# A change to a kernel

A Trainium2 kernel in Tile. Each change is traced through the code before it is run; then its result is given, and at the end why.

## The inputs

From the reference program:

~~~python
D_MODEL = 1024
BATCH = 1
SEQ = 512
DEPTH = 1
GRID_W = 64
CTX_LEN = 256
HEAD_DIM = 64
ATTN_Q_HEADS = 8
ATTN_KV_HEADS = 2
ATTN_GROUP = ATTN_Q_HEADS // ATTN_KV_HEADS
WINDOW = 128
ATTN_BLOCK = 128
ROPE_BASE = 10000.0
DN_HEADS = 8
DN_HEAD_DIM = 64
CONV_W = 3
CHUNK = 64
N_DIR = 2
D_FF = 4 * D_MODEL
EPS = 1e-6
NEG_INF = -1e30
ATTN_WIDTH = ATTN_Q_HEADS * HEAD_DIM
KV_WIDTH = ATTN_KV_HEADS * HEAD_DIM
DN_WIDTH = DN_HEADS * DN_HEAD_DIM
IN_SPLITS = (ATTN_WIDTH, KV_WIDTH, KV_WIDTH, DN_WIDTH, DN_WIDTH, DN_WIDTH, DN_WIDTH,
             N_DIR * DN_HEADS, N_DIR * DN_HEADS, D_MODEL, D_MODEL)
IN_WIDTH = 4 * DN_WIDTH + ATTN_WIDTH + 2 * KV_WIDTH + 2 * N_DIR * DN_HEADS + 2 * D_MODEL
DEPTH_2 = 2
POOL_WIDTH = 512
POOL_WINDOWS = (2, 4, 8, 16)
POOL_GROUPS = len(POOL_WINDOWS)
POOL_GC = POOL_WIDTH // POOL_GROUPS
N_HEADS = 4
V_DIM = 2 * HEAD_DIM
QK_WIDTH = N_HEADS * 2 * HEAD_DIM
ATTN_WIDTH_2 = N_HEADS * V_DIM
MIX_WIDTH = POOL_WIDTH + ATTN_WIDTH_2
def setup_inputs(seed=0):
    out = dict(first_inputs(seed))
    for name, value in second_inputs(seed + 1).items():
        if name != "x":
            out[name + "_2"] = value
    return out
def setup_inputs(seed=0):
    import zlib
    import numpy as np
    out = dict(_drawn_inputs(seed))
    spreads = {}
    factors = {'ctx': 3.89,
     'g_norm1': 2.672,
     'q_norm_g': 8.0,
     'k_norm_g': 8.0,
     'attn_sink': 8.0,
     'dn_norm_g': 5.29,
     'g_mix_2': 7.854,
     'g_mlp_2': 4.124,
     'lam_q2_2': 5.594,
     'g_subln_2': 22.165}
    for name, (base, spread) in spreads.items():
        noise = np.random.default_rng([zlib.crc32(name.encode()), seed]).standard_normal(out[name].shape)
        drawn = base * np.exp(spread * noise) if base else spread * noise
        out[name] = __import__('jax').numpy.asarray(drawn.astype(out[name].dtype))
    for name, factor in factors.items():
        out[name] = (out[name] * factor).astype(out[name].dtype)
    return out
~~~

## The kernel

This version passes the check below. Parts that the changes do not touch are left out, as marked.

~~~python
import math
from contextlib import ExitStack
import numpy as np
import concourse.bass as bass
from concourse import mybir
from concourse.masks import make_identity
F32 = mybir.dt.float32
F32R = mybir.dt.float32r
AF = mybir.ActivationFunctionType
ALU = mybir.AluOpType
AX = mybir.AxisListType
PSUM = bass.MemoryType.PSUM
DRAM = bass.MemoryType.DRAM
P = 128
D = 1024
S = 512
L = 256
KT = D // P
# ... lines 19 to 22 left out
CH = 64
# ... lines 24 to 40 left out
    same = part // CH == free // CH
# ... lines 42 to 58 left out
    row = np.repeat(np.arange(S // GRID_W), GRID_W).astype(np.float32)
# ... lines 60 to 69 left out
class Trunk:
    def __init__(self, ctx, tc, I, out):
        self.ctx, self.tc, self.nc, self.I, self.out = ctx, tc, tc.nc, I, out
        self.n = 0
        self.rr = 0
        self.latest = None
# ... lines 76 to 78 left out
    def T(self, pool, shape, tag, dt=F32, bufs=None):
        self.n += 1
        kw = {} if bufs is None else {"bufs": bufs}
        return pool.tile(list(shape), dt, tag=tag, name=f"{tag}_{self.n}", **kw)
    def pool(self, name, bufs=1, space=None, side=None, ctx=None):
# ... lines 84 to 100 left out
    def setup(self):
        nc, I = self.nc, self.I
# ... lines 103 to 120 left out
        self.v.update(c=v[:, 0:8], cc=v[:, 8:16], b_ada=v[:, 16:64], g1=v[:, 64:72], g2=v[:, 72:80],
                      conv=v[:, 80:116])
    def setup2(self):
        I = self.I
# ... lines 125 to 132 left out
    def vectors(self, r0, n):
        nc = self.nc
        with ExitStack() as c:
            st = self.T(self.pool("vb", side="right", ctx=c), (P, P), "vs")
            nc.sync.dma_start(out=st[:n, :], in_=self.I["vec"][r0:r0 + n, :])
            ps = self.psum()
            nc.tensor.transpose(ps[:, :n], st[:n, :], self.ident[:n, :n])
# ... lines 140 to 142 left out
    def silu_pair(self, pool, c, cc):
        nc = self.nc
        s = self.T(pool, (P, KT, 62), "silu%d" % self.n)
        nc.vector.memset(s, 0.0)
        for j, v in enumerate((c, cc)):
            t = self.T(pool, (P, KT), "sgt%d" % self.n)
# ... lines 149 to 178 stand in the diff
        ps = self.psum()
        for b in range(4):
            nc.tensor.matmul(ps[:, 32 * b:32 * b + 32], res[:, b * P:(b + 1) * P],
                             self.cst[:, C_SEL:C_SEL + 32], start=True, stop=True)
        self.ada_out(ps[:, 0:128].rearrange("p (b n j) -> p n b j", b=4, j=2)[:, 0:nb], bias, mod, n0, n1)
    def ada_beside(self, pool, sT, w, bias, mod, n0, n1):
        nc = self.nc
        nb = n1 - n0
        parts = [(i, k) for i in range(nb) for k in range(KT)]
        loaded = {}
        def fetch(x):
            if x < len(parts) and x not in loaded:
                i, k = parts[x]
                loaded[x] = self.T(pool, (P, 512), "wada")
                nc.sync.dma_start(out=loaded[x], in_=w[P * k:P * k + P, (n0 + i) * 512:(n0 + i + 1) * 512])
        sums = self.T(pool, (P, nb, 2, 16), "asum", bufs=1)
        for x, (i, k) in enumerate(parts):
            for y in range(3):
                fetch(x + y)
            wt = loaded.pop(x)
            if k == 0:
                acc = [self.T(pool, (P, 512), f"aacc{j}", bufs=1) for j in range(2)]
            for j in range(2):
                c = sT[:, k, 30 + j:31 + j]
                if k == 0:
                    with self.tc.issue_after(self.latest.ins):
                        nc.vector.tensor_scalar(acc[j], wt, c, None, ALU.mult)
                else:
                    nc.vector.scalar_tensor_tensor(acc[j], wt, c, acc[j], ALU.mult, ALU.add)
                if k == KT - 1:
                    turned = self.T(pool, (P, 512), "wada")
                    nc.vector.transpose(out=turned, in_=acc[j])
                    nc.vector.tensor_reduce(sums[:, i, j, :], turned.rearrange("p (c r) -> p c r", r=32), AX.X, ALU.add)
            if k % 4 == 3:
                yield
        ps = self.psum()
        for q in range(4):
            nc.tensor.matmul(ps[32 * q:32 * q + 32, 0:8 * nb], self.cst[:, C_SEL:C_SEL + 32],
                             sums.rearrange("p n j (b q) -> p (n j) b q", q=4)[:, :, :, q], start=True, stop=True)
        self.ada_out(ps[:, 0:8 * nb].rearrange("p (n j b) -> p n b j", j=2, b=4), bias, mod, n0, n1)
    def ada_out(self, ps, bias, mod, n0, n1):
        nb = n1 - n0
        sl = slice(4 * n0, 4 * n1)
        self.nc.vector.tensor_tensor(
            mod[:, sl, :].rearrange("p (n b) j -> p n b j", b=4),
            ps,
            bias[:, sl].rearrange("p (n b) -> p n b", b=4).unsqueeze(3).to_broadcast([P, nb, 4, 2]), ALU.add)
    def scale_of(self, mod, unit, g, tag):
        a = self.T(self.const, (P, KT, 2), tag)
# ... lines 228 to 230 left out
    def square(self, pool, n, k):
        nc = self.nc
        x, T = self.res[n]
# ... lines 234 to 236 left out
        else:
            sq = self.T(pool, (P, 512), "nsq")[:, :T]
# ... lines 239 to 243 left out
        acc, rb, T = self.acc[n], self.rb[n], self.res[n][1]
        nt = T // P
        ps = self.psum()
# ... lines 247 to 258 left out
        ps = self.psum()
# ... lines 260 to 262 left out
    def norm_mod(self, pool, n, a, b, hi, lo, bufs=None):
        nc = self.nc
        x, T = self.res[n]
# ... lines 266 to 300 left out
    def side_by_side(*gens):
        live = [[0, max(n, 1), g] for g, n in gens if g is not None]
        while live:
            x = min(live, key=lambda y: (y[0] + 0.5) / y[1])
            try:
                next(x[2])
                x[0] += 1
            except StopIteration:
                live.remove(x)
                continue
            yield
# ... lines 312 to 322 left out
    def behind(self, gen, marks):
        end = object()
        while True:
            with ExitStack() as c:
                if len(marks) > 1:
                    c.enter_context(self.tc.issue_after(marks[-2].ins))
                if next(gen, end) is end:
                    return
            yield
    @staticmethod
    def seq(*gens):
        for x in gens:
            yield from x
    def weave(self, *gens):
        self.run_all(self.side_by_side(*gens))
# ... lines 338 to 341 left out
    def plan_w(self, *ws):
        for w in ws:
            W = self.wW * D // w.shape[0]
            for c0 in range(0, w.shape[1], W):
                self.plan.append([w[:, c0:c0 + W], None])
    def fetch_w(self):
        if self.plan and self.plan[0][1] is None:
            st, hi, lo = (self.T(self.wst, (P, KT, self.wW), n, dt, bufs)
                          for n, dt, bufs in (("wst", F32, self.wbufs), ("whi", F32R, 2), ("wlo", F32R, 2)))
            src = self.plan[0][0]
            W = src.shape[1]
            st, hi, lo = (t.rearrange("p k n -> p (k n)").rearrange("p (k n) -> p k n", n=W) for t in (st, hi, lo))
# ... lines 354 to 366 left out
    def mm3(self, ps, lhs, rhs, kts, first=True, last=True):
        self.run_all(self.mm3_steps(ps, lhs, rhs, kts, first, last))
    def mm3_steps(self, ps, lhs, rhs, kts, first=True, last=True):
# ... lines 370 to 378 left out
        hi, lo = w
        name, mh, ml, T = mov
        k0, kts = ks
        kw = 0 if hi.shape[1] == kts else k0
        ps = self.psum()
# ... lines 384 to 396 left out
    def by_stream(self, b, movs, consume, beside, after=None):
# ... lines 398 to 407 left out
        hi, lo = pairs["x"]
# ... lines 409 to 425 left out
    def block1(self):
        nc, I, v = self.nc, self.I, self.v
        b1 = ExitStack()
        keep = self.pool("b1keep", ctx=b1)
        self.mod = self.T(self.const, (P, 48, 2), "mod0")
        w_ada = I["w_ada"][0]
# ... lines 432 to 437 left out
        hc = [self.T(hcpool, (P, KT, L), f"hc{i}", F32R) for i in "hl"]
# ... lines 439 to 442 left out
        st, whi, wlo = (self.T(self.wst, (P, KT, 288), n, dt)
                        for n, dt in (("wst", F32), ("whi", F32R), ("wlo", F32R)))
        with ExitStack() as c:
            early = self.pool("st_tok", side="right", ctx=c)
            wada = self.pool("st_ada", 4, side="right", ctx=c)
# ... lines 448 to 450 left out
            def load(n):
# ... lines 452 to 454 left out
            sT = self.silu_pair(big, v["c"], v["cc"])
            mods = self.ada(wada, sT, w_ada, v["b_ada"], self.mod, 0, 4)
            self.res, self.rb = {}, {}
            def turned(n, tok, nt):
# ... lines 459 to 463 left out
                for t in range(nt):
                    sq = self.T(small, (P, D), "tsq")
# ... lines 466 to 502 left out
        sT = self.silu_pair(keep, v["c"], v["cc"])
# ... lines 504 to 513 left out
        def conv(which, base, ev):
            def f(m, name, ps):
# ... lines 516 to 523 left out
                sg = self.T(ev, (P, S), "csg")[:, :T]
# ... lines 525 to 527 left out
            def tokens(m, sg, T, t0, nt):
                pt = self.psum()[:, :T]
# ... lines 530 to 534 left out
                else:
                    sq = self.T(ev, (P, S), "cy")[:, :T]
# ... lines 537 to 567 left out
        for m in range(2):
            self.run_all(self.fm_tile(w, m * P, (0, KT), cm, keys, m))
        self.run_all(self.tm_block(whi, wlo, 288, x_st, 0, keep_akv))
        w0.close()
        self.weave((self.seq(*[self.fm_tile(w, m * P, (0, KT), xm, keys, m) for m in range(2)],
# ... lines 573 to 580 left out
        def rest():
            yield from self.dense_fm_steps(0, 2, [xm], conv("q", 0, ev))
            yield from self.dense_fm_steps(0, 2, [xm], gate(szd))
            yield from self.dense_fm_steps(0, 4, [xm], gate(sgd_["sga"]))
            yield from self.dense_fm_steps(0, 4, [xm], gate(sgd_["sgd"]))
# ... lines 586 to 589 left out
        yA = [self.T(ya, (P, 4, S), f"yA{i}", F32R) for i in "hl"]
        with ExitStack() as c:
            kv, units = self.window_attention(c, akv, aq, yA)
            self.weave((self.take(rest, 39), 39), (self.seq(kv, units), 130))
# ... lines 594 to 601 left out
        def attn_half():
            with ExitStack() as c:
                pool = self.pool("ah", 1, side="right", ctx=c)
                two = self.pool("ah2", 2, side="right", ctx=c)
                st = None
                for m in range(KT + 1):
                    now = st
                    if m < KT:
                        st, ga = self.T(pool, (P, 4, P), "wst"), self.T(two, (P, S), "ga")
                        nc.sync.dma_start(out=st, in_=I["w_br_attn"][0][:, m * P:(m + 1) * P].rearrange(
                            "(kt p) n -> p kt n", p=P))
# ... lines 613 to 619 stand in the diff
                    if now:
                        n, g, hi_, lo_ = now
                        ps = self.psum()
                        yield from self.mm3_steps(ps, (lambda k: hi_[:, k, :], lambda k: lo_[:, k, :]),
                                                  (lambda k: yA[0][:, k, :], lambda k: yA[1][:, k, :]), 4)
                        nc.vector.tensor_tensor(g, ps, g, ALU.mult)
# ... lines 626 to 633 stand in the diff
            yD.extend(self.T(yp, (P, 4, S), f"yD{i}", F32R) for i in "hl")
            yD.append([self.T(yp, (P, 4, P), "sz", bufs=2) for i in range(2)])
            yield
        oacc = self.delta(tokd, (rest, 33), fill, others, szd, yD)
        b1.close()
        self.merge(yD[:2], sgd_, xd, yAs)
# ... lines 640 to 645 left out
    def delta_gates(self, pool, one, akv):
        nc, I = self.nc, self.I
        dl = self.dl = {}
# ... lines 649 to 652 left out
        dl["mask"] = self.T(pool, (P, 2, CH), "gmask")
# ... lines 654 to 656 left out
        nc.scalar.dma_start(out=dl["mask"].rearrange("p d i -> p (d i)"), in_=I["cst"][:, C_MSK:C_CF])
        sh = [P, 6, 16]
        sh4 = [P, 6, 2, 8]
        be = dl["be"] = self.T(pool, sh4, "gbe")
# ... lines 661 to 664 left out
        nc.vector.tensor_tensor(x, ab[:, :, 0:16], dtb.unsqueeze(1).to_broadcast(sh), ALU.add)
# ... lines 666 to 670 left out
        nc.vector.tensor_scalar(u, e, 1.0, None, ALU.add)
        ln = self.T(one, sh, "gln")
        nc.scalar.activation(ln, u, AF.Ln)
        nc.vector.tensor_scalar(u, u, -1.0, None, ALU.add)
# ... lines 675 to 681 left out
        nc.vector.tensor_tensor(ln, ln, z, ALU.add)
        nc.vector.scalar_tensor_tensor(ln, x, 0.0, ln, ALU.max, ALU.add)
# ... lines 684 to 689 left out
        ps = self.psum()
# ... lines 691 to 700 left out
        egs = dl["egs"] = self.T(pool, [P, 2, 2, 6, 4], "gegs")
        for e in range(2):
            sl = slice(64 * e, 64 * e + 64)
# ... lines 704 to 714 left out
        for i, src in enumerate((G, be, eG)):
            pt = self.psum()
# ... lines 717 to 724 left out
    def delta(self, tokd, early, free, late, szd, yD):
        nc = self.nc
        ident, dl = self.ident, self.dl
# ... lines 728 to 730 left out
        one = self.pool("d1", 1, ctx=ds)
# ... lines 732 to 734 left out
        M = [self.T(one, [P, 32, CH], f"M{g}") for g in range(3)]
        X, rec = {}, {}
        half = [slice(CH * c, CH * c + CH) for c in range(2)]
        def prep(t, pool, pool2, loaded={}):
            lat = t >= 2
            def fetch(t):
                if t in loaded:
# ... lines 742 to 746 left out
                qt = qd = None
                if t >= 2:
                    qt = self.T(pool2, [P, 512], "qtok")
                    nc.sync.dma_start(out=qt, in_=tokd["q"][t])
                for c in range(2):
                    nc.sync.dma_start(out=Gb[half[c]].rearrange("p d h t -> p (d h t)"),
                                      in_=dl["rows"][0, c, 16 * t:16 * t + 16, :].rearrange("a b -> (a b)")
                                      .partition_broadcast(CH))
                    nc.sync.dma_start(out=bb[half[c]].rearrange("p h t -> p (h t)"),
                                      in_=dl["rows"][1, c, 16 * t:16 * t + 8, :].rearrange("a b -> (a b)")
                                      .partition_broadcast(CH))
                if t >= 2:
                    qd = self.T(rp, [P, 8, P], "qd")
                    for e in range(2):
                        nc.sync.dma_start(out=qd[half[e]], in_=dl["erows"][16 * t + e:16 * t + 16:2, :]
                                          .partition_broadcast(CH))
                loaded[t] = Gb, bb, kt, qt, qd
            fetch(t)
            Gb, bb, kt, qt, qd = loaded[t]
# ... lines 766 to 768 left out
            nc.vector.tensor_tensor(Gb, Gb, dl["G"][:, t].unsqueeze(3).to_broadcast([P, 2, 8, CH]), ALU.subtract)
            kT = self.T(pool, [P, 4, P], "kTd")
            qT = self.T(pool, [P, 4, P], "qTd") if lat else None
            for src, dst in ((kt, kT), (qt, qT)):
                if src is None:
                    continue
                pt = self.psum(True)
# ... lines 776 to 781 stand in the diff
            yield
            ps = [self.psum(True) for _ in range(2)]
            for e in range(2):
                for i, x in enumerate((kT, qT) if lat else (kT,)):
                    for r in range(4):
                        for c in range(2):
                            cs = slice(256 * i + r * CH, 256 * i + r * CH + CH)
                            nc.tensor.matmul(ps[e][half[c], cs], kT[half[e], r, half[c]], x[half[e], r, half[c]],
                                             start=True, stop=True)
                yield
            for d in range(2):
                s = self.step_of(t, d)
                m = M[s // 2][:, 16 * (s % 2) + 8 * d:16 * (s % 2) + 8 * d + 8]
                for e in range(2):
# ... lines 796 to 802 stand in the diff
                for e in range(2):
# ... lines 804 to 821 stand in the diff
            for j in range(31):
                n, w = 31 - j, j + 1
                t = tmp[:, 0:n * w].rearrange("a (r c) -> a r c", c=w)
                nc.vector.tensor_tensor(t, Lw[:, j + 1:, j:j + 1].to_broadcast([P, n, w]),
# ... lines 826 to 849 stand in the diff
                    nc.scalar.activation(Pm[s1], ps[s1], AF.Copy, scale=-1.0)
                yield
                po = self.psum(True)
# ... lines 853 to 866 stand in the diff
            def fetch(s):
                if s > 5 or (s, d) in loads:
                    return
                t = self.tile_of(s, d)
                k, v, kb = (self.T(pool, [P, 8, CH], f"{n}{d}", bufs=2) for n in ("kc", "vc", "kb"))
# ... lines 872 to 878 stand in the diff
                t, k, v, kb = loads[s, d]
                lat = s >= 2
                p0 = 16 * (s % 2) + 8 * d
                WT = self.T(pool, [P, 4, P], f"WT{d}")
                for c in range(2):
                    ps = self.psum(True)
                    for h in range(8):
                        nc.tensor.matmul(ps[half[h % 2], h // 2 * CH:h // 2 * CH + CH], kb[half[c], h, :],
                                         O[half[c], p0 + h, :], start=True, stop=True)
                    nc.scalar.activation(WT[:, :, half[c]], ps[:, 0:256].rearrange("p (r t) -> p r t", t=CH), AF.Copy)
                yield
                fetch(s + 1)
                U = self.T(pd, (P, 512), "u")
                u = self.T(pool, [P, 8, CH], f"u{d}")
                for h in range(8):
                    for c in range(2):
                        self.latest = nc.tensor.matmul(
                            U[half[c], h * CH:(h + 1) * CH], O[half[c], p0 + h, :], v[half[c], h, :],
                                         start=h == 0, stop=h == 7 and s == 0 and c == d)
                yield
                states = []
                for i, c in enumerate((0, 1) if d == 0 else (1, 0)):
                    hc = half[c]
                    S0 = St.get(d)
# ... lines 903 to 918 stand in the diff
                        for h in range(8):
                            self.latest = nc.tensor.matmul(
                                ps[half[h % 2], h // 2 * CH:(h // 2 + 1) * CH], k[hc, h, :], u[hc, h, :],
# ... lines 922 to 943 stand in the diff
                        nc.vector.tensor_tensor(oacc[:, t - 2], oacc[:, t - 2], ps, ALU.add)
                        yield from output(t - 2, d)
                yield
# ... lines 947 to 957 stand in the diff
            r = self.T(one, (P, 8), f"dr{i}")
            nc.vector.tensor_reduce(r, sq, AX.X, ALU.add)
            nc.vector.tensor_scalar(r, r, 1.0 / 64, EPS, ALU.mult, ALU.add)
            nc.gpsimd.tensor_tensor(r, r, self.mh[:, :8], ALU.pow)
            nc.vector.tensor_tensor(sq, o8, r.unsqueeze(2).to_broadcast([P, 8, CH]), ALU.mult)
            yield
            ps = self.psum(True)
            for k in range(4):
                nc.tensor.transpose(ps[:, k * P:(k + 1) * P], sq[:, 2 * k:2 * k + 2, :].rearrange("p a t -> p (a t)"),
# ... lines 967 to 969 left out
            nc.scalar.activation(yD[0][:, :, cs], y, AF.Copy)
            nc.vector.tensor_tensor(yD[1][:, :, cs], y, yD[0][:, :, cs].bitcast(F32), ALU.subtract)
            yield
        seq = self.seq
        with ExitStack() as c:
            s1 = self.pool("d3", 1, ctx=c)
            s2 = self.pool("d4", 2, ctx=c)
            preps = [prep(t, s1, s2) for t in TILES]
# ... lines 978 to 1003 stand in the diff
    def head_rms(self, pool, src, H, tag):
        nc = self.nc
        sq = self.T(pool, (P, H, 64), tag + "sq")
        nc.scalar.activation(sq, src, AF.Square)
        r = self.T(pool, (P, H), tag + "r")
        nc.vector.tensor_reduce(r, sq, AX.X, ALU.add)
        nc.vector.tensor_scalar(r, r, 1.0 / 64, EPS, ALU.mult, ALU.add)
        nc.gpsimd.tensor_tensor(r, r, self.mh[:, :H], ALU.pow)
        return r
    def rope(self, pool, dst, src, H, C, Sn, blk, tag):
        nc = self.nc
        nb = 64 // (2 * blk)
        nc.vector.tensor_tensor(dst, src, C.unsqueeze(1).to_broadcast([P, H, 64]), ALU.mult)
        t2 = self.T(pool, (P, H, 64), tag + "sq")
        for b in range(nb):
            o = b * 2 * blk
            for a, z in ((o, o + blk), (o + blk, o)):
                nc.gpsimd.tensor_tensor(t2[:, :, a:a + blk], src[:, :, z:z + blk],
                                        Sn[:, a:a + blk].unsqueeze(1).to_broadcast([P, H, blk]), ALU.mult)
        nc.vector.tensor_tensor(dst, dst, t2, ALU.add)
    def window_attention(self, ctx, akv, aq, yA):
        nc, I = self.nc, self.I
        one = self.pool("wa1", 1, side="right", ctx=ctx)
        two = self.pool("wa2", 2, side="right", ctx=ctx)
# ... lines 1028 to 1033 left out
        tabs = {n: (self.T(one, (P, 4, 64), "C" + n), self.T(one, (P, 4, 64), "S" + n)) for n in "qk"}
# ... lines 1035 to 1041 left out
        def kv():
            nc.scalar.activation(mR, self.cst[:, C_WP:C_WP + 2 * P].rearrange("p (a b) -> p a b", b=P), AF.Copy)
            nc.vector.tensor_scalar(nsink, sink, -1.0, None, ALU.mult)
            for n in "kq":
                (C, Sn), g = tabs[n], gs[n]
                nc.vector.tensor_tensor(C, rp[:, 0], g.unsqueeze(1).to_broadcast([P, 4, 64]), ALU.mult)
                for o in (0, 32):
                    for a, z in ((o, o + 16), (o + 16, o)):
                        nc.vector.tensor_tensor(Sn[:, :, a:a + 16], rp[:, 1, :, a:a + 16],
                                                g[:, z:z + 16].unsqueeze(1).to_broadcast([P, 4, 16]), ALU.mult)
# ... lines 1052 to 1111 left out
        def front(u):
# ... lines 1113 to 1115 left out
            W = nl * P + 256
# ... lines 1117 to 1147 left out
        def back(u):
            n, g, kb, Pt = u["n"], u["g"], u["kb"], u["Pt"]
            po = self.psum(True)
            late = []
            def pv(i, key, ph, pl):
# ... lines 1153 to 1155 left out
            for i, (key, o) in enumerate(kb):
                pt = self.psum(True)
# ... lines 1158 to 1169 left out
            for e in range(2):
                hi, lo = (y[64 * e:64 * e + 64, 2 * g:2 * g + 2, n * P:(n + 1) * P] for y in yA)
                src = po[0:64, 256 * e:256 * e + 256].rearrange("p (w t) -> p w t", t=P)
# ... lines 1173 to 1175 left out
        def units():
# ... lines 1177 to 1179 left out
            for i, u in enumerate(us):
                nxt = us[i + 1] if i + 1 < len(us) else None
# ... lines 1182 to 1185 left out
    def merge(self, yD, sgd_, xd, ms):
        nc, I, v = self.nc, self.I, self.v
        mod = self.mod
# ... lines 1189 to 1235 left out
    def mlp(self, names, a, mod, final=False, more=None):
        nc = self.nc
        with ExitStack() as c:
# ... lines 1239 to 1243 left out
            def norm(n, hi, lo):
                j = J[n]
                return self.norm_mod(ev, n, lambda k: a[:, k, j:j + 1], lambda k: mod[:, 24 + k, j:j + 1], hi, lo, 4)
            def rms_norm(n, *parts):
                yield from self.rms_steps(ev, n)
                norm(n, *parts)
                yield
            def norm_xb(n, *parts):
                if "c" not in names:
                    yield from self.rms_steps(ev, n)
                norm(n, *parts)
                yield
            def up(m, n, ps):
                T = self.res[n][1]
                t = self.T(ev, (P, S + 16), "nt", bufs=4)[:, :T]
# ... lines 1259 to 1264 left out
                self.latest = nc.vector.tensor_tensor(lo, s2, hi.bitcast(F32), ALU.subtract)
            mv = lambda t, ns=names: [(n, *t[n], self.res[n][1]) for n in ns]
            gate = lambda m, n: mod[:, 40 + m, J[n]:J[n] + 1]
# ... lines 1268 to 1270 left out
            def dense(b0, b1, movs, consume):
                self.weave((self.dense_fm_steps(b0, b1, movs, consume), 6 * (b1 - b0) * len(movs)),
# ... lines 1273 to 1290 left out
                                                                   "c": (self.rms_steps(ev, "xb"), 4)})
                    else:
                        self.dense_fm(3, 4, mv(hid), res)
    def ada2(self, ctx, l, n0, n1, on_pe=None):
        if n0 == 0:
# ... lines 1296 to 1302 stand in the diff
        with ExitStack() as c:
            pool = self.pool("c2l", side="right", ctx=c)
            tok = self.T(pool, (P, 2, D), "ctok")
            for t in range(2):
                nc.scalar.dma_start(out=tok[:, t, :], in_=self.I["ctx_2"][0][t * P:(t + 1) * P, :])
            for k in range(KT):
# ... lines 1309 to 1316 left out
    def layer2(self, l):
        nc, I, v = self.nc, self.I, self.v
        last = l == 1
        mod = self.mod2[l]
        am = self.scale_of(mod, 8, v["g_mix"][l], f"am{l}")
# ... lines 1322 to 1325 left out
        Q = {"x": self.T(left, (P, 4, 512), "qx")}
# ... lines 1327 to 1335 left out
        U = {n: self.T(upool, (P, 4, T + 16), "u" + n) for n, T in (("x", S), ("c", L)) if n in Q}
        lv = self.T(upool, (P, 4, 64), "lamv")
        for i, n in enumerate(("lam_q1_2", "lam_k1_2", "lam_q2_2", "lam_k2_2")):
# ... lines 1339 to 1343 left out
        nc.vector.tensor_reduce(l2, lp, AX.X, ALU.add)
        nc.scalar.activation(l2, l2, AF.Exp)
        nlam = self.T(small, (P, 1), "nlam")
        nc.vector.tensor_tensor(nlam, l2[:, 1:2], l2[:, 0:1], ALU.subtract)
        nc.vector.tensor_scalar(nlam, nlam, -lam_init, None, ALU.add)
        gs = self.T(small, (P, 1), "gs")
        nc.vector.tensor_scalar(gs, v["g_sub"][:, l:l + 1], 1.0 - lam_init, None, ALU.mult)
        with ExitStack() as c:
# ... lines 1352 to 1363 left out
            cs = [(t, (*hs["c"], t * P)) for t in range(2)]
# ... lines 1365 to 1367 left out
            def queries(tt, b, ps):
                dst = (Q["x"][:, tt - 2] if tt >= 2 else Q["c"][:, tt])[:, b * 256:(b + 1) * 256].rearrange(
                    "p (h f) -> p h f", f=64)
                src = ps[:, :256].rearrange("p (h f) -> p h f", f=64)
# ... lines 1372 to 1377 left out
            def keys(tt, b, ps):
                hi, lo = (K[:, tt, 4 * b:4 * b + 4, i, :] for i in range(2))
                src = ps[:, :256].rearrange("p (h f) -> p h f", f=64)
# ... lines 1381 to 1427 left out
        with ExitStack() as c:
# ... lines 1429 to 1431 left out
            nb = 2 if last else 4
# ... lines 1433 to 1439 left out
    def pool_sums(self, U, pool):
        nc = self.nc
        for n, u in U.items():
            T = S if n == "x" else L
            for g, w in enumerate(WINDOWS):
                src = u[:, g, :]
                half, margin = 1, w // 2
                a, b = -(margin - 1), T + margin - 1
                prev = src
                while True:
                    nxt = self.T(pool, (P, S + 16), "nt")
# ... lines 1451 to 1507 left out
        one = self.pool("da1", 1, side=side, ctx=ctx)
        four = self.pool("da4", 4, side=side, ctx=ctx)
        psc = self.pool("psS2", 2, PSUM, ctx=ctx)
        heads, units, marks = [], [], []
# ... lines 1512 to 1644 left out
        two = self.pool("da2", 2, side=side, ctx=ctx)
        self.weave((front(units[0]), 1), (prep(1), 1), (self.take(fill, 1), 1))
        per = -(-(nfill - 7) // len([u for u in units if u["n"] == "x"]))
# ... lines 1648 to 1711 left out
def kernel(**inputs):
# ... lines 1713 to 1716 left out
    arrays, I = {}, {}
    for name, a in laid_out(inputs).items():
        a = np.ascontiguousarray(a)
        arrays[f"in_{name}_dram"] = a
        I[name] = nc.dram_tensor(f"in_{name}_dram", a.shape, mybir.dt.from_np(a.dtype), kind="ExternalInput").ap()
# ... lines 1722 to 1726 left out
~~~

## The check

Each version is built for the chip and then run in the instruction-level simulator with its race detector on. The run must end, and the outputs must be finite and agree with the reference within bounds. A version can fail by a data race, a semaphore race, a deadlock, NaN or inf, wrong values, a read of memory that it has not written, or a refusal by the build. The simulator fills memory that was never written with NaN and refuses most reads of bytes that still belong to an earlier tile. Tile gives a tile its slot at its first write; tiles of one tag take their slots in the order in which the code first writes them, while other ready work may be reordered; a deadlock over slots is found when the kernel is built. The race detector takes semaphore waits and drains, with what follows from them, as order. Queue order serves between TensorE's matmuls and transposes, except in the row-tile case below; on another engine it does not order a compute instruction's write after an earlier compute instruction's read, whatever the distance. It also counts as data races, when nothing orders them, two engines on one PSUM bank and 32-partition quadrant, reads included; two matmuls from different row tiles of one tiling mode into one bank and quadrant; and two Pool instructions in which different Q7 cores both read or both write the same 16 partitions, the cores being counted from each operand's start partition. A wait on an engine's compute instruction covers its earlier compute instructions. Most reads of SBUF or PSUM bytes last written under another tensor's name are refused, padding included.

## Change 1, to the kernel above

~~~diff
--- before.py
+++ after.py
@@ -149,30 +149,28 @@
             nc.scalar.activation(t, v, AF.Sigmoid)
             nc.vector.tensor_tensor(s[:, :, 30 + j], t, v, ALU.mult)
         return s
-    def ada(self, pool, sT, w, bias, mod, n0, n1, kc=4, depth=1, bufs=None):
+    def ada(self, pool, sT, w, bias, mod, n0, n1, W=512, depth=1, bufs=None):
         nc = self.nc
         nb = n1 - n0
-        parts = [(i, k) for i in range(nb) for k in range(0, KT, kc)]
+        parts = [(i, k, c) for i in range(nb) for k in range(0, KT, 4) for c in range(0, 512, W)]
         loaded = {}
         def fetch(x):
             if x < len(parts) and x not in loaded:
-                i, k = parts[x]
-                wt = loaded[x] = (
-                    bufs[x % len(bufs)] if isinstance(bufs, list) else self.T(pool, (P, kc, 512), "wada", bufs=bufs))
-                cols = slice((n0 + i) * 512, (n0 + i + 1) * 512)
-                self.load = nc.sync.dma_start(out=wt, in_=w[P * k:P * (k + kc), cols].rearrange(
+                i, k, c = parts[x]
+                wt = loaded[x] = self.T(pool, (P, 4, W), "wada", bufs=bufs)
+                cols = slice((n0 + i) * 512 + c, (n0 + i) * 512 + c + W)
+                self.load = nc.sync.dma_start(out=wt, in_=w[P * k:P * (k + 4), cols].rearrange(
                     "(kt p) n -> p kt n", p=P))
         ps = self.psum()
-        for x, (i, k0) in enumerate(parts):
+        for x, (i, k0, c) in enumerate(parts):
             for y in range(depth + 1):
                 fetch(x + y)
-            for k in range(k0, k0 + kc):
-                g = k % 4
-                nc.tensor.matmul(ps[32 * g:32 * g + 32, :], sT[:, k, 30 - 2 * i:62 - 2 * i], loaded[x][:, k - k0, :],
-                                 start=i == 0 and k < 4, stop=i == nb - 1 and k >= 4)
+            for g in range(4):
+                nc.tensor.matmul(ps[32 * g:32 * g + 32, c:c + W], sT[:, k0 + g, 30 - 2 * i:62 - 2 * i],
+                                 loaded[x][:, g, :], start=i == 0 and k0 == 0 and c == 0,
+                                 stop=i == nb - 1 and k0 > 0 and c + W == 512)
             del loaded[x]
-            if (k0 + kc) % 4 == 0:
-                yield
+            yield
         res = self.T(pool, (P, 512), "rada", bufs=1)
         nc.vector.tensor_copy(res, ps)
         yield
@@ -613,7 +611,7 @@
                         nc.sync.dma_start(out=ga, in_=sgd_["sga"][:, m, :])
                         hi, lo = (self.T(two, (P, 4, P), n, F32R, bufs) for n, bufs in (("whi", 2), ("wlo", 1)))
                         nc.scalar.activation(hi, st, AF.Copy)
-                        nc.gpsimd.tensor_tensor(lo, st, hi.bitcast(F32), ALU.subtract)
+                        nc.vector.tensor_tensor(lo, st, hi.bitcast(F32), ALU.subtract)
                         nc.scalar.activation(ga, ga, AF.Sigmoid)
                         st = (m, ga, hi, lo)
                     yield
@@ -626,8 +624,8 @@
                         nc.scalar.dma_start(out=sgd_["sga"][:, n, :], in_=g)
                         yield
         def others(pool):
-            ada = self.ada(pool, sT, w_ada, v["b_ada"], self.mod, 4, 12, 1, 3, 4)
-            return (self.seq(attn_half(), place()), 40), (self.seq(ada, self.ada2(None, 0, 0, 4, pool)), 25)
+            ada = self.ada(pool, sT, w_ada, v["b_ada"], self.mod, 4, 12, 256, 3, 4)
+            return (self.seq(attn_half(), place()), 40), (self.seq(ada, self.ada2(None, 0, 0, 4, pool)), 50)
         yD = []
         def place():
             yp = self.pool("yAD", side="right", ctx=yAs)
@@ -776,6 +774,10 @@
                 for r in range(4):
                     nc.tensor.transpose(pt[:, r * P:(r + 1) * P], src[:, r * P:(r + 1) * P], ident)
                 nc.scalar.activation(dst.rearrange("p r t -> p (r t)"), pt, AF.Copy)
+                if src is qt:
+                    qd4 = qd.rearrange("p (d r) t -> p d r t", d=2)
+                    nc.vector.tensor_tensor(qd4, qd4, pt.rearrange("p (r t) -> p r t", t=P).unsqueeze(1)
+                                            .to_broadcast([P, 2, 4, P]), ALU.mult)
                 yield
             nc.scalar.activation(Gb, Gb, AF.Abs)
             nc.scalar.activation(Gb, Gb, AF.Exp, scale=-1.0)
@@ -796,7 +798,7 @@
                     nc.vector.tensor_tensor(m[:, e::2], Gb[:, d, e::2],
                                             ps[e][:, 0:256].rearrange("p (r t) -> p r t", t=CH), ALU.mult)
                 b = bb if d == 0 else dl["be"][:, t, 1, :].unsqueeze(2).to_broadcast([P, 8, CH])
-                nc.gpsimd.tensor_tensor(m, m, b, ALU.mult)
+                nc.vector.tensor_tensor(m, m, b, ALU.mult)
             yield
             if lat:
                 R = self.T(rp, [P, 2, 8, CH], "R")
@@ -804,18 +806,18 @@
                     nc.vector.tensor_tensor(R[:, :, e::2], Gb[:, :, e::2],
                                             ps[e][:, 256:512].rearrange("p (r t) -> p r t", t=CH).unsqueeze(1)
                                             .to_broadcast([P, 2, 4, CH]), ALU.mult)
-                nc.gpsimd.tensor_tensor(R, R, dl["mask"].unsqueeze(2).to_broadcast([P, 2, 8, CH]), ALU.mult)
-                qd4 = qd.rearrange("p (d r) t -> p d r t", d=2)
-                nc.gpsimd.tensor_tensor(qd4, qd4, qT.unsqueeze(1).to_broadcast([P, 2, 4, P]), ALU.mult)
+                nc.vector.tensor_tensor(R, R, dl["mask"].unsqueeze(2).to_broadcast([P, 2, 8, CH]), ALU.mult)
                 rec[t] = R, qd4
                 yield
         def subst(g):
             Lw = self.T(one, [P, 32, 32], "Lw")
             x = X[g] = self.T(one, [P, 32, 32], f"X{g % 2}")
             tmp = self.T(one, [P, 256], "tmp")
+            Md = self.T(one, [P, 32, 32], f"X{1 - g % 2}")
             for b in range(4):
                 sl, cs = slice(32 * b, 32 * b + 32), slice(32 * (b % 2), 32 * (b % 2) + 32)
-                nc.vector.transpose(Lw[sl], M[g][sl, :, cs].rearrange("a p r -> a r p"))
+                nc.scalar.activation(Md[sl], M[g][sl, :, cs], AF.Copy)
+            nc.vector.transpose(Lw, Md.rearrange("a p r -> a r p"))
             nc.gpsimd.memset(x, 0.0)
             nc.gpsimd.memset(x.rearrange("a r c -> a (r c)")[:, 0:1024:33], 1.0)
             yield
@@ -826,24 +828,24 @@
                                         x[:, j:j + 1, 0:w].to_broadcast([P, n, w]), ALU.mult)
                 nc.vector.tensor_tensor(x[:, j + 1:, 0:w], x[:, j + 1:, 0:w], t, ALU.subtract)
                 yield
-        def merges(g, O1, O2, pool):
+        def merges(g, O, pool):
             x, m = X[g], M[g]
             lo, hi = slice(0, 32), slice(32, 64)
+            parts = lambda o, d: o.rearrange("a (s p) c -> a s p c", s=2)[:, :, 8 * d:8 * d + 8]
             for c in half:
-                for o, s0, cs in ((O1, 0, lo), (O2, 8, hi)):
-                    z = slice(c.start + 32, c.stop) if o is O1 else slice(c.start, c.start + 32)
-                    nc.gpsimd.memset(o[z].rearrange("a (s p) c -> a s p c", s=2)[:, :, s0:s0 + 8, cs], 0.0)
-            for b in range(4):
-                sl, cs = slice(32 * b, 32 * b + 32), (lo, hi)[b % 2]
-                nc.vector.transpose(O1[sl, :, cs].rearrange("a p r -> a r p"), x[sl])
-                nc.vector.transpose(O2[sl, :, cs].rearrange("a p c -> a c p"), x[sl].rearrange("a r c -> a c r"))
-                yield
+                for d, cs in ((0, lo), (1, hi)):
+                    z = slice(c.start + 32, c.stop) if d == 0 else slice(c.start, c.start + 32)
+                    nc.gpsimd.memset(parts(O[z], d)[:, :, :, cs], 0.0)
+            Z1, Z2 = (self.T(pool, [P, 32, 32], n, bufs=1) for n in ("Z1", "Z2"))
+            nc.vector.transpose(Z2.rearrange("a p c -> a c p"), x.rearrange("a r c -> a c r"))
+            nc.vector.transpose(Z1.rearrange("a p r -> a r p"), x)
+            yield
             B = [(slice(CH * c, CH * c + 32), slice(CH * c + 32, CH * c + CH)) for c in range(2)]
             for q0 in (0, 16):
                 ps = self.psum(True)
                 for i in range(16):
                     for s0, s1 in B:
-                        nc.tensor.matmul(ps[s1, 32 * i:32 * i + 32], m[s0, q0 + i, hi], O2[s0, q0 + i, lo],
+                        nc.tensor.matmul(ps[s1, 32 * i:32 * i + 32], m[s0, q0 + i, hi], Z2[s0, q0 + i, :],
                                          start=True, stop=True)
                 Pm = self.T(pool, [P, 512], "Pm", bufs=1)
                 for s0, s1 in B:
@@ -853,14 +855,19 @@
                 for i in range(8):
                     for s0, s1 in B:
                         cs = slice(32 * i, 32 * i + 32)
-                        nc.tensor.matmul(po[s0, cs], Pm[s1, cs], O1[s1, q0 + i, hi], start=True, stop=True)
+                        nc.tensor.matmul(po[s0, cs], Pm[s1, cs], Z1[s1, q0 + i, :], start=True, stop=True)
                     for s0, s1 in B:
                         cs = slice(256 + 32 * i, 288 + 32 * i)
-                        nc.tensor.matmul(po[s1, cs], O1[s1, q0 + 8 + i, hi], Pm[s1, cs], start=True, stop=True)
+                        nc.tensor.matmul(po[s1, cs], Z1[s1, q0 + 8 + i, :], Pm[s1, cs], start=True, stop=True)
+                if q0 == 0:
+                    for b in range(4):
+                        sl, cs = slice(32 * b, 32 * b + 32), (lo, hi)[b % 2]
+                        for d, z in enumerate((Z1, Z2)):
+                            nc.scalar.activation(parts(O[sl], d)[:, :, :, cs], parts(z[sl], d), AF.Copy)
                 for s0, s1 in B:
                     z12, z21 = (po[s, o:o + 256].rearrange("a (p c) -> a p c", c=32) for s, o in ((s0, 0), (s1, 256)))
-                    nc.scalar.activation(O1[s0, q0:q0 + 8, hi], z12, AF.Copy)
-                    nc.vector.tensor_copy(O2[s1, q0 + 8:q0 + 16, lo], z21)
+                    nc.scalar.activation(O[s0, q0:q0 + 8, hi], z12, AF.Copy)
+                    nc.vector.tensor_copy(O[s1, q0 + 8:q0 + 16, lo], z21)
                 yield
         St = {}
         def chain(g, d, O, pool, loads={}):
@@ -872,7 +879,7 @@
                 nc.scalar.dma_start(out=k.rearrange("p h f -> p (h f)"), in_=tokd["k"][t])
                 nc.scalar.dma_start(out=v.rearrange("p h f -> p (h f)"), in_=tokd["v"][t])
                 for x, y, f in ((kb, k, "nbg"), (v, v, "be"), (k, k, "ktl")):
-                    nc.gpsimd.tensor_tensor(x, y, dl[f][:, t, d, :].unsqueeze(2).to_broadcast([P, 8, CH]), ALU.mult)
+                    nc.vector.tensor_tensor(x, y, dl[f][:, t, d, :].unsqueeze(2).to_broadcast([P, 8, CH]), ALU.mult)
                 loads[s, d] = t, k, v, kb
             fetch(2 * g)
             for s in (2 * g, 2 * g + 1):
@@ -903,16 +910,15 @@
                     states.append((c, S0))
                     last = s == 5 and i == 1
                     if S0 is not None:
-                        for r in range(4):
-                            self.latest = nc.tensor.matmul(U[hc, r * P:(r + 1) * P], WT[:, r, hc], S0[:, r, :],
-                                             start=False, stop=r == 3)
+                        for h in range(8):
+                            e = half[h % 2]
+                            self.latest = nc.tensor.matmul(U[hc, h * CH:(h + 1) * CH], WT[e, h // 2, hc],
+                                                           S0[e, h // 2, :], start=False, stop=h == 7)
                     nc.scalar.activation(u[hc].rearrange("p h f -> p (h f)"), U[hc], AF.Copy)
                     if S0 is not None and not last:
                         Sg = self.T(pool, [P, 4, CH], f"Sg{d}")
-                        for e in half:
-                            nc.gpsimd.tensor_tensor(
-                                Sg[e], S0[e, :, e], dl["egs"][e, c, d, t, :].unsqueeze(2).to_broadcast([CH, 4, CH]),
-                                ALU.mult)
+                        nc.vector.tensor_tensor(
+                            Sg, S0, dl["egs"][:, c, d, t, :].unsqueeze(2).to_broadcast([P, 4, CH]), ALU.mult)
                     yield
                     if not last:
                         ps = self.T(pd, (P, 512), "d")
@@ -922,22 +928,23 @@
                                              start=True, stop=True)
                         S1 = St[d] = SS[d][(2 * s + i) % 3]
                         pv = ps[:, 0:256].rearrange("p (r f) -> p r f", f=CH)
-                        for e in half:
-                            if S0 is None:
-                                nc.vector.tensor_copy(S1[e, :, e], pv[e])
-                            else:
-                                nc.vector.tensor_tensor(S1[e, :, e], Sg[e], pv[e], ALU.add)
+                        if S0 is None:
+                            nc.vector.tensor_copy(S1, pv)
+                        else:
+                            nc.vector.tensor_tensor(S1, Sg, pv, ALU.add)
                     yield
                 if lat:
                     R, qd = rec[t]
                     ps = self.psum(True)
+                    for h in range(8):
+                        for c in half:
+                            nc.tensor.matmul(ps[c, h * CH:(h + 1) * CH], R[c, d, h, :], u[c, h, :],
+                                             start=h == 0, stop=False)
                     for c, S0 in states:
-                        for r in range(4):
-                            nc.tensor.matmul(ps[half[c], r * P:(r + 1) * P], qd[:, d, r, half[c]], S0[:, r, :],
-                                             start=r == 0, stop=False)
                         for h in range(8):
-                            nc.tensor.matmul(ps[half[c], h * CH:(h + 1) * CH], R[half[c], d, h, :], u[half[c], h, :],
-                                             start=False, stop=h == 7)
+                            e = half[h % 2]
+                            nc.tensor.matmul(ps[half[c], h * CH:(h + 1) * CH], qd[e, d, h // 2, half[c]],
+                                             S0[e, h // 2, :], start=False, stop=h == 7)
                     if s < 4:
                         nc.scalar.activation(oacc[:, t - 2], ps, AF.Copy)
                     else:
@@ -947,11 +954,11 @@
         def output(j, i):
             cs = slice(j * P, (j + 1) * P)
             z = yD[2][i]
-            sg, sq = (N[2][:, 16 * i + 8 * x:16 * i + 8 * x + 8, :] for x in range(2))
+            sg, sq = (O[0][:, 16 * i + 8 * x:16 * i + 8 * x + 8, :] for x in range(2))
             y = sg.rearrange("p (k a) t -> p k (a t)", k=4)
             nc.sync.dma_start(out=z, in_=szd[:, :, cs])
             nc.scalar.activation(y, z, AF.Sigmoid)
-            nc.gpsimd.tensor_tensor(z, z, y, ALU.mult)
+            nc.vector.tensor_tensor(z, z, y, ALU.mult)
             yield
             o8 = oacc[:, j].rearrange("p (h f) -> p h f", f=CH)
             nc.scalar.activation(sq, o8, AF.Square)
@@ -978,26 +985,22 @@
             self.weave((seq(preps[0], preps[1], subst(0), preps[2], preps[3], preps[4], preps[5]), 66),
                        (self.take(early[0], 20), 20))
         op = self.pool("d6", 1, ctx=ds)
-        N = [self.T(op, [P, 32, CH], f"O{i + 1}") for i in range(2)]
-        self.weave((seq(merges(0, *N, op), subst(1), subst(2)), 72), (early[0], early[1] - 20))
+        O = [self.T(op, [P, 32, CH], "O0"), M[0], M[1]]
+        self.weave((merges(0, O[0], op), 5), (early[0], early[1] - 20))
         oacc = free()
         ch = self.pool("d5", 1, ctx=ds)
-        N.append(self.T(ch, [P, 32, CH], "O3"))
-        O = [(N[0], N[1]), (N[2], M[0]), (M[1], N[0])]
-        mg = [None] + [merges(g, *O[g], op) for g in (1, 2)]
-        SS = [[self.T(ch, [P, 4, P], f"S{d}{i}") for i in range(3)] for d in range(2)]
-        for x in SS[0] + SS[1]:
-            nc.gpsimd.memset(x, 0.0)
+        SS = [[self.T(ch, [P, 4, CH], f"S{d}{i}") for i in range(3)] for d in range(2)]
         marks = []
         def both(g):
-            yield from self.side_by_side(*[(marked(chain(g, d, O[g][d], ch)), 14) for d in range(2)])
+            yield from self.side_by_side(*[(marked(chain(g, d, O[g], ch)), 14) for d in range(2)])
         def marked(gen):
             for _ in gen:
                 if self.latest is not None:
                     marks.append(self.latest)
                 yield
-        self.weave((seq(self.side_by_side((both(0), 28), (mg[1], 8)), self.side_by_side((both(1), 28), (mg[2], 8)),
-                        both(2)), 105), *[(self.behind(x, marks), n) for x, n in late(ch)])
+        nxt = lambda g: (seq(subst(g), merges(g, O[g], op)), 37)
+        self.weave((seq(self.side_by_side((both(0), 28), nxt(1)), self.side_by_side((both(1), 28), nxt(2)),
+                        both(2)), 160), *[(self.behind(x, marks), n) for x, n in late(ch)])
         ds.close()
         self.share(False)
         return oacc
@@ -1296,7 +1299,7 @@
             self.mod2[l] = self.T(self.const, (P, 48, 2), f"mod2_{l}")
         args = self.sT2, self.I["w_ada_2"][l], self.v["b_ada_2"][l], self.mod2[l], n0, n1
         if on_pe is not None:
-            return self.ada(on_pe, *args, 1, 3, 4)
+            return self.ada(on_pe, *args, 256, 3, 4)
         return self.ada_beside(self.pool("ada3", 3, ctx=ctx), *args)
     def load_ctx2(self):
         nc = self.nc
~~~

### Trace

1. The hunks, in order.
- `ada`: parts become `(i, k, c)`; tag "wada" becomes `(P, 4, W)`; matmuls write `ps[32g:32g+32, c:c+W]` with new start/stop.
- `attn_half`: the `lo` subtract moves from GpSimd to VectorE.
- `others` and `ada2`: arguments `256, 3, 4`; weave weight 50.
- `prep`: the `qd4` multiply moves ahead, onto VectorE, reading PSUM `pt`; the `m` and `R` multiplies move to VectorE.
- `subst`: new tile `Md` under tag `X{1 - g % 2}`; four ScalarE copies, one VectorE transpose into `Lw`.
- `merges`: one `O`; new `Z1`, `Z2`; ScalarE copies of the diagonal blocks into `O`.
- `chain`: fetch multiplies to VectorE; the state matmuls into `U` and into the output `ps` become per-head K=64 matmuls; `Sg`, `S1` use whole tiles.
- `output`: scratch moves from `N[2]` to `O[0]`.
- Tail of `delta`: `O = [O0, M[0], M[1]]`, `SS` is `[P, 4, CH]` with no memset, `subst(1)` and `subst(2)` move beside `both`.

2. `ada` with W=256. Parts run (0,0,0), (0,0,256), (0,4,0), (0,4,256), (1,0,0) and on. Only (0,0,0) has `start=True`, on all four quadrants, columns 0:256. Does (0,0,256) add onto stale data? The Trainium skill, "PSUM — Partial Sum Buffer", states that a first matmul clears the written-bits of the whole bank on the quadrants it writes, and a later matmul overwrites where bits are clear. So columns 256:512 are overwritten at (0,0,256) and accumulate from (0,4,256). The values are right. With depth 3, four "wada" tiles are live against `bufs=4`, as before. "wada" is 4 KiB a slot; the block1 call keeps W=512 and its old shape.

3. `prep`. ScalarE reads `pt` into `dst` and VectorE now reads the same `pt`. Both accesses are to one PSUM tile, and Tile serializes two engines on one bank within a tensor. `qd` is written by the DMAs in `fetch`. `src is qt` with `qt` None is skipped by `continue`, and `kt` is never None, so `qd4` is set exactly when `lat`. One PSUM input, one SBUF input, both from partition 0: legal.

4. `subst` slots. Pool `one` has one buffer per tag. g=0: x on X0, Md on X1. g=1: Md takes X0 while X[0] is read last by the two transposes of `merges(0)`, issued earlier; x takes X1 after Md(0) was read by the `Lw` transpose. g=2: x on X0 after Md(1), Md on X1 after X[1], whose readers in `merges(1)` come earlier in the code. Each release precedes the next first write, so no slot cycle forms. `Md` is fully written by the four quadrant copies before the transpose reads it.

5. `merges` coverage of `O`. For d=0 (p 0:8, 16:24): diagonal blocks from `Z1`, block (s0, hi) from `z12`, block (s1, lo) from the memset. For d=1 (p 8:16, 24:32): diagonal from `Z2`, (s1, lo) from `z21`, (s0, hi) zeroed. Every byte that `chain` reads is written. `O[1]` is `M[0]`, last read in `merges(0)`; `O[2]` is `M[1]`, last read in `merges(1)`; `m` for group g is `M[g]`, never the `O` being written. In `output`, `O[0]` was last read by `both(0)`, and the output runs at s ≥ 4, in `both(2)`. These are tracked SBUF tiles, so Tile orders the overwrites.

6. `SS` without memset. The first use, s=0, has `S0 is None` and `tensor_copy(S1, pv)` fills all 128 partitions × 256 columns; `ps` for "d" is written at `half[h % 2]`, columns `h // 2 * CH`, covering both halves × 0:256. Later reads see written data.

7. The state matmuls into `U`. Before, `WT[:, r, hc]` and `S0[:, r, :]` spanned 128 partitions: one row tile. Now:
`nc.tensor.matmul(U[hc, h * CH:(h + 1) * CH], WT[e, h // 2, hc], S0[e, h // 2, :], ...)` with `e = half[h % 2]`.
The Trainium skill, "TensorE: Matmul & The Clock Gate", states that the row tile position comes from the operands' SBUF start partition and the column position from the output's start partition.
First trip with a state: s=0, d=0, i=1, c=1, `hc` = 64:128.
- h=0: operands at partition 0, tile (0, 64), output `U[64:128, 0:64]`.
- h=1: operands at partition 64, tile (64, 64), output `U[64:128, 64:128]`.
- h=2 returns to row 0; h=7 is row 64, columns 448:512.
`U` is `(P, 512)` fp32, 2 KiB a partition, one bank. All eight matmuls are 64×64 tiles, one tiling mode, and write quadrants 2 and 3 of that bank, alternating row tiles. What orders h=0 and h=1? They are neighbours on TensorE with disjoint columns, and Tile gives two TensorE instructions queue order only. The PSUM page warns that different row tiles may not access one bank at once and that such writes into one bank × quadrant raise the collision. The check counts exactly this pair as a data race. No wait on a TensorE result stands between them: the ScalarE read of `U[hc]` comes after h=7. The race is there on every schedule.

8. The same pattern elsewhere. In the output group, `qd[e, d, h // 2, half[c]]` and `S0[e, ...]` alternate rows 0 and 64 into `ps[half[c], ...]`, one bank, the same quadrants: a second race, first met at s=2. By contrast the `R[c] · u[c]` matmuls send row c to output half c, and the "d" matmuls keep one row `hc` for both halves; these share no quadrant across rows. In `merges`, `po[s0]` and `po[s1]` both use row s1, and the two chunks write different quadrants.

9. Accumulation flags. `start=h == 0` for each `c` clears only that half's quadrants, then later heads overwrite cleared columns and the `qd` matmuls add. The `U` flags keep their old structure. Shapes agree: lhsT [64, 64], rhs [64, 64], output [64, 64]. Whether the builder checks the stop flags is not shown.

10. Space. Pool d6 loses one 8 KiB `O` tile and gains `Z1`, `Z2` at 4 KiB each; d5 loses O3 (8 KiB) and 6 KiB of `SS`, while "wada" grows from 8 to 16 KiB. The net is not growth.

11. Weighing. The `ada` flags, the X-tag reuse, the `O` coverage and the removed memsets each close on their lines. The build is expected to accept the tiled matmuls, whose operands share a start partition. The certain fault is step 7: alternating row tiles into one bank and quadrant of `U`, reached in `both(0)` at s=0, i=1, before the like fault of step 8. The forecast is a data race reported as a PSUM bank conflict between TensorE row tiles.

Verdict before the run: it fails with a data race (chance of passing: 5 in 100).

### Result

The version failed with a data race.

~~~text
PsumBankConflict: PSUM bank conflict (core 0): PE WRITE(u_744_4509) and the earlier PE WRITE(u_744_4509) both use PSUM bank 4, partitions 64-95, and nothing orders them: the earlier instruction is PE instruction #2454 and engine PE is only synchronized with PE instructions through #2440. PSUM collision: two Tensor Engine matmuls from different row tiles (stationary operands at SBUF partitions 0 and 64, tiling mode 64x64) write the same PSUM bank quadrant (partitions 64-127 and 64-127) without ordering. The PE array runs different row tiles of one tiling mode concurrently; on trn2 this is NRT error 1004 (PSUM_COLLISION) at 4 or more fp32 columns per matmul and silently wrong sums at 1-2 columns.
Prior Instruction I-4648 :  PE Matmult wait:S[DVE_49]>=614 out=[dt.float32@u_744_4509_set+32768:[[512, 64], [1, 64]]] in=[dt.float32@S00_708_4387_set:[[256, 64], [1, 64]], dt.float32@WT0_722_4413_set+64:[[512, 64], [1, 64]]] start_tensor_calc=False stop_tensor_calc=False tile_size=(64, 64) tile_position=(0, 64) 
Current Instruction I-4649 :  PE Matmult out=[dt.float32@u_744_4509_set+32832:[[512, 64], [1, 64]]] in=[dt.float32@S00_708_4387_set+16384:[[256, 64], [1, 64]], dt.float32@WT0_722_4413_set+32832:[[512, 64], [1, 64]]] start_tensor_calc=False stop_tensor_calc=False tile_size=(64, 64) tile_position=(64, 64) 
~~~

## Trying a fix

Step 7 found this: the two writes of u_744_4509, tile positions (0, 64) and (64, 64), are heads 0 and 1. A repair must give each bank quadrant one row tile; K=128 matmuls on zero-padded states keep the state matmuls on one row tile without another PSUM bank, and mend step 8's output group too.

~~~diff
--- before.py
+++ after.py
@@ -911,13 +911,14 @@
                     last = s == 5 and i == 1
                     if S0 is not None:
-                        for h in range(8):
-                            e = half[h % 2]
-                            self.latest = nc.tensor.matmul(U[hc, h * CH:(h + 1) * CH], WT[e, h // 2, hc],
-                                                           S0[e, h // 2, :], start=False, stop=h == 7)
+                        for r in range(4):
+                            self.latest = nc.tensor.matmul(U[hc, r * P:(r + 1) * P], WT[:, r, hc], S0[:, r, :],
+                                                           start=False, stop=r == 3)
                     nc.scalar.activation(u[hc].rearrange("p h f -> p (h f)"), U[hc], AF.Copy)
                     if S0 is not None and not last:
                         Sg = self.T(pool, [P, 4, CH], f"Sg{d}")
-                        nc.vector.tensor_tensor(
-                            Sg, S0, dl["egs"][:, c, d, t, :].unsqueeze(2).to_broadcast([P, 4, CH]), ALU.mult)
+                        for e in half:
+                            nc.vector.tensor_tensor(
+                                Sg[e], S0[e, :, e], dl["egs"][e, c, d, t, :].unsqueeze(2).to_broadcast([CH, 4, CH]),
+                                ALU.mult)
                     yield
                     if not last:
@@ -929,8 +930,9 @@
                         S1 = St[d] = SS[d][(2 * s + i) % 3]
                         pv = ps[:, 0:256].rearrange("p (r f) -> p r f", f=CH)
-                        if S0 is None:
-                            nc.vector.tensor_copy(S1, pv)
-                        else:
-                            nc.vector.tensor_tensor(S1, Sg, pv, ALU.add)
+                        for e in half:
+                            if S0 is None:
+                                nc.vector.tensor_copy(S1[e, :, e], pv[e])
+                            else:
+                                nc.vector.tensor_tensor(S1[e, :, e], Sg[e], pv[e], ALU.add)
                     yield
                 if lat:
@@ -942,8 +944,7 @@
                                              start=h == 0, stop=False)
                     for c, S0 in states:
-                        for h in range(8):
-                            e = half[h % 2]
-                            nc.tensor.matmul(ps[half[c], h * CH:(h + 1) * CH], qd[e, d, h // 2, half[c]],
-                                             S0[e, h // 2, :], start=False, stop=h == 7)
+                        for r in range(4):
+                            nc.tensor.matmul(ps[half[c], r * P:(r + 1) * P], qd[:, d, r, half[c]], S0[:, r, :],
+                                             start=False, stop=r == 3)
                     if s < 4:
                         nc.scalar.activation(oacc[:, t - 2], ps, AF.Copy)
@@ -990,5 +991,7 @@
         oacc = free()
         ch = self.pool("d5", 1, ctx=ds)
-        SS = [[self.T(ch, [P, 4, CH], f"S{d}{i}") for i in range(3)] for d in range(2)]
+        SS = [[self.T(ch, [P, 4, P], f"S{d}{i}") for i in range(3)] for d in range(2)]
+        for x in SS[0] + SS[1]:
+            nc.vector.memset(x, 0.0)
         marks = []
         def both(g):
~~~

Each state matmul now spans all 128 rows, so no two row tiles of one mode meet in a quadrant. The memset zeros outside the diagonal blocks are never overwritten, so paired heads stay separate. The states take 6 KiB a partition more, which brings d5 back to its total before change 1: 12 + 16 against 8 + 12 + 8 KiB. The remaining risk is a later fault in the reordered substitutions or merges that this race hid. Chance of passing: 85 in 100.

The patched version passed the check.

The run confirms the patched order of the `U` and output matmuls in the simulator; the patched version was not run on a chip. It cures the fault by keeping the state matmuls on one row tile, not by a wait between them. It gives up the 64-row state matmuls, the compact `SS` and the single-instruction `Sg` and `S1` updates. "A repair must give each bank quadrant one row tile" is too strong: row tiles of different tiling modes may share one, and a wait between the row tiles would also serve.

## Why change 1 failed

The rule is in the Trainium skill, "PSUM — Partial Sum Buffer": matmuls from different row tiles of one tiling mode may not write one bank quadrant unordered, disjoint columns included. Before the change, `WT[:, r, hc]` and `S0[:, r, :]` spanned 128 partitions, so all four matmuls used one row tile and queue order served. A chip would be harmed: at 64 columns per matmul, message and skill both give error 1004.

The trace in hindsight. Step 7 decided it, naming the exact pair and the trip on which it is first met.

The doubt of step 9 about stop flags is not settled: the build accepted the kernel, which does not show whether it checks them. The patched version keeps the code of steps 2 to 5, which supports their closures in the simulator. The race of step 8 was never reached, and the patched version does not have its pattern; the whole-tile `SS` of step 6 has no passing run behind it. Step 3's "`kt` is never None" rested on left-out lines.

To carry over. When a change splits a 128-partition matmul into 64-partition ones, list for each the operand start partition and the PSUM bank and quadrants of its output. Unordered matmuls of one tiling mode with different operand starts must not share a bank quadrant, even on disjoint columns.
